# Placement of the MoBA head stages in the step plan, and the storage type of the GLA level masks

A Trainium2 kernel in Tile, reviewed for correctness before it was run.

## The reference

~~~python
import math
import jax, jax.numpy as jnp
from jax import lax
import numpy as np
D_MODEL = 1024
BATCH = 1
SEQ = 256
DEPTH = 1
MOBA_HEAD_DIM = 64
MOBA_HEADS = (D_MODEL // 2) // MOBA_HEAD_DIM
MOBA_WIDTH = MOBA_HEADS * MOBA_HEAD_DIM
MOBA_BLOCK = 256
MOBA_TOPK = 3
Q_BLOCK = 128
GLA_HEADS = 4
GLA_VAL_DIM = (D_MODEL // 2) // GLA_HEADS
GLA_KEY_DIM = GLA_VAL_DIM // 2
GLA_VWIDTH = GLA_HEADS * GLA_VAL_DIM
GLA_KWIDTH = GLA_HEADS * GLA_KEY_DIM
GLA_GATE_RANK = 16
GLA_GATE_TAU = 16.0
GLA_CHUNK = 64
MIX_WIDTH = MOBA_WIDTH + GLA_VWIDTH
IN_COLS = 3 * MOBA_WIDTH + 2 * GLA_KWIDTH + 2 * GLA_VWIDTH + GLA_GATE_RANK
D_FF = 256 * ((8 * D_MODEL // 3 + 255) // 256)
CONV_WIDTH = 3
ROPE_THETA = 10000.0
EPS = 1e-6
kernel_name = "hymba_moba_gla_convglu"
def rms_norm(x, g):
    xf = x.astype(jnp.float32)
    y = xf * lax.rsqrt(jnp.mean(xf * xf, axis=-1, keepdims=True) + EPS)
    return (y * g.astype(jnp.float32)).astype(x.dtype)
def rope(t, pos):
    hd = t.shape[-1]
    inv_freq = 1.0 / (ROPE_THETA ** (jnp.arange(0, hd, 2, dtype=jnp.float32) / hd))
    ang = pos.astype(jnp.float32)[:, None] * inv_freq[None, :]
    cos = jnp.cos(ang).astype(t.dtype)
    sin = jnp.sin(ang).astype(t.dtype)
    t1, t2 = t[..., : hd // 2], t[..., hd // 2:]
    return jnp.concatenate([t1 * cos - t2 * sin, t2 * cos + t1 * sin], axis=-1)
def moba_attention(q, k, v):
    B, H, S, hd = q.shape
    nb = -(-S // MOBA_BLOCK)
    n_sel = min(MOBA_TOPK, nb)
    pad = nb * MOBA_BLOCK - S
    padw = ((0, 0), (0, 0), (0, pad), (0, 0))
    kp = jnp.pad(k, padw).reshape(B, H, nb, MOBA_BLOCK, hd)
    vp = jnp.pad(v, padw).reshape(B, H, nb, MOBA_BLOCK, hd)
    k_mean = jnp.mean(kp, axis=3)
    q = q * (hd ** -0.5)
    n_qb = S // Q_BLOCK
    gather = jax.vmap(jax.vmap(lambda blocks, idx: blocks[idx]))
    block_ids = jnp.arange(nb)
    def one_query_block(c):
        q0 = c * Q_BLOCK
        qc = lax.dynamic_slice_in_dim(q, q0, Q_BLOCK, axis=2)
        own = q0 // MOBA_BLOCK
        qpos = q0 + jnp.arange(Q_BLOCK)
        gate = jnp.einsum('bhqd,bhnd->bhqn', qc, k_mean).astype(jnp.float32)
        gate = jnp.where((block_ids < own)[None, None, None, :], gate, -jnp.inf)
        top_s, top_i = lax.top_k(gate, n_sel)
        valid = top_s > -jnp.inf
        kg = gather(kp, top_i)
        vg = gather(vp, top_i)
        s_sel = jnp.einsum('bhqd,bhqnkd->bhqnk', qc, kg).astype(jnp.float32)
        s_sel = jnp.where(valid[..., None], s_sel, -jnp.inf)
        s_sel = s_sel.reshape(B, H, Q_BLOCK, n_sel * MOBA_BLOCK)
        k_own = lax.dynamic_index_in_dim(kp, own, axis=2, keepdims=False)
        v_own = lax.dynamic_index_in_dim(vp, own, axis=2, keepdims=False)
        kpos = own * MOBA_BLOCK + jnp.arange(MOBA_BLOCK)
        s_own = jnp.einsum('bhqd,bhkd->bhqk', qc, k_own).astype(jnp.float32)
        s_own = jnp.where(qpos[:, None] >= kpos[None, :], s_own, -jnp.inf)
        p = jax.nn.softmax(jnp.concatenate([s_sel, s_own], axis=-1), axis=-1).astype(v.dtype)
        p_sel = p[..., : n_sel * MOBA_BLOCK].reshape(B, H, Q_BLOCK, n_sel, MOBA_BLOCK)
        p_own = p[..., n_sel * MOBA_BLOCK:]
        return (jnp.einsum('bhqnk,bhqnkd->bhqd', p_sel, vg)
                + jnp.einsum('bhqk,bhkd->bhqd', p_own, v_own))
    out = lax.map(one_query_block, jnp.arange(n_qb))
    return out.transpose(1, 2, 0, 3, 4).reshape(B, H, S, hd)
def gla_attention(q, k, v, log_a):
    B, H, S, dk = q.shape
    dv = v.shape[-1]
    C = GLA_CHUNK
    nc = S // C
    f32 = jnp.float32
    def to_chunks(t):
        return t.astype(f32).reshape(B, H, nc, C, t.shape[-1]).transpose(2, 0, 1, 3, 4)
    qc = to_chunks(q * (dk ** -0.5))
    kc, vc = to_chunks(k), to_chunks(v)
    G = jnp.cumsum(to_chunks(log_a), axis=3)
    causal = jnp.tril(jnp.ones((C, C), dtype=bool))
    def step(state, inp):
        q_, k_, v_, G_ = inp
        diff = G_[:, :, :, None, :] - G_[:, :, None, :, :]
        decay = jnp.exp(jnp.where(causal[None, None, :, :, None], diff, -jnp.inf))
        A = jnp.einsum('bhtd,bhsd,bhtsd->bhts', q_, k_, decay)
        o = (jnp.einsum('bhts,bhsv->bhtv', A, v_)
             + jnp.einsum('bhtd,bhdv->bhtv', q_ * jnp.exp(G_), state))
        G_last = G_[:, :, -1:, :]
        state = (jnp.exp(G_last)[:, :, 0, :, None] * state
                 + jnp.einsum('bhsd,bhsv->bhdv', k_ * jnp.exp(G_last - G_), v_))
        return state, o
    state0 = jnp.zeros((B, H, dk, dv), f32)
    _, o = lax.scan(step, state0, (qc, kc, vc, G))
    return o.transpose(1, 2, 0, 3, 4).reshape(B, H, S, dv)
def causal_dwconv(h, w, b):
    S = h.shape[1]
    hp = jnp.pad(h, ((0, 0), (CONV_WIDTH - 1, 0), (0, 0)))
    return sum(w[j] * hp[:, j:j + S] for j in range(CONV_WIDTH)) + b
def split_heads(t, n_heads):
    B, S, W = t.shape
    return t.reshape(B, S, n_heads, W // n_heads).transpose(0, 2, 1, 3)
def merge_heads(t):
    B, H, S, d = t.shape
    return t.transpose(0, 2, 1, 3).reshape(B, S, H * d)
def setup_inputs(seed: int = 0) -> dict:
    key = jax.random.key(seed)
    ks = jax.random.split(key, 16)
    f32 = jnp.float32
    D, L = D_MODEL, DEPTH
    nrm = lambda k, shape, fan: jax.random.normal(k, shape, f32) * (fan ** -0.5)
    return {
        "x": jax.random.normal(ks[0], (BATCH, SEQ, D), f32),
        "attn_norm_g": 1.0 + 0.02 * jax.random.normal(ks[1], (L, D), f32),
        "w_in": nrm(ks[2], (L, D, IN_COLS), D),
        "w_gate_up": nrm(ks[3], (L, GLA_GATE_RANK, GLA_KWIDTH), GLA_GATE_RANK),
        "b_gate": 0.1 * jax.random.normal(ks[4], (L, GLA_KWIDTH), f32),
        "gla_norm_g": 1.0 + 0.02 * jax.random.normal(ks[5], (L, GLA_HEADS, GLA_VAL_DIM), f32),
        "w_out": nrm(ks[6], (L, MIX_WIDTH, D), MIX_WIDTH),
        "ffn_norm_g": 1.0 + 0.02 * jax.random.normal(ks[7], (L, D), f32),
        "w_ffn_up": nrm(ks[8], (L, D, 2 * D_FF), D),
        "conv_w": nrm(ks[9], (L, CONV_WIDTH, 2 * D_FF), CONV_WIDTH),
        "conv_b": 0.02 * jax.random.normal(ks[10], (L, 2 * D_FF), f32),
        "w_ffn_down": nrm(ks[11], (L, D_FF, D), D_FF),
        "final_norm_g": 1.0 + 0.02 * jax.random.normal(ks[12], (D,), f32),
    }
def reference(x, attn_norm_g, w_in, w_gate_up, b_gate, gla_norm_g, w_out,
              ffn_norm_g, w_ffn_up, conv_w, conv_b, w_ffn_down, final_norm_g):
    B, S, _ = x.shape
    pos = jnp.arange(S)
    o_mq = 0
    o_mk = o_mq + MOBA_WIDTH
    o_mv = o_mk + MOBA_WIDTH
    o_gq = o_mv + MOBA_WIDTH
    o_gk = o_gq + GLA_KWIDTH
    o_gv = o_gk + GLA_KWIDTH
    o_gr = o_gv + GLA_VWIDTH
    o_gg = o_gr + GLA_VWIDTH
    for l in range(DEPTH):
        xn = rms_norm(x, attn_norm_g[l])
        proj = xn @ w_in[l]
        mq = rope(split_heads(proj[..., o_mq:o_mk], MOBA_HEADS), pos)
        mk = rope(split_heads(proj[..., o_mk:o_mv], MOBA_HEADS), pos)
        mv = split_heads(proj[..., o_mv:o_gq], MOBA_HEADS)
        y_moba = merge_heads(moba_attention(mq, mk, mv))
        gq = split_heads(proj[..., o_gq:o_gk], GLA_HEADS)
        gk = split_heads(proj[..., o_gk:o_gv], GLA_HEADS)
        gv = split_heads(proj[..., o_gv:o_gr], GLA_HEADS)
        gr = proj[..., o_gr:o_gg]
        gate_lr = proj[..., o_gg:]
        log_a = jax.nn.log_sigmoid((gate_lr @ w_gate_up[l] + b_gate[l]).astype(jnp.float32)) / GLA_GATE_TAU
        og = gla_attention(gq, gk, gv, split_heads(log_a, GLA_HEADS))
        og = og * lax.rsqrt(jnp.mean(og * og, axis=-1, keepdims=True) + EPS)
        og = og * gla_norm_g[l].astype(jnp.float32)[None, :, None, :]
        y_gla = merge_heads(og).astype(x.dtype) * jax.nn.silu(gr)
        x = x + jnp.concatenate([y_moba, y_gla], axis=-1) @ w_out[l]
        hn = rms_norm(x, ffn_norm_g[l])
        h = causal_dwconv(hn @ w_ffn_up[l], conv_w[l], conv_b[l])
        h_gate, h_val = h[..., :D_FF], h[..., D_FF:]
        x = x + (jax.nn.silu(h_gate) * h_val) @ w_ffn_down[l]
    return rms_norm(x, final_norm_g)
_drawn_inputs = setup_inputs
def setup_inputs(seed=0):
    import zlib
    import numpy as np
    out = dict(_drawn_inputs(seed))
    spreads = {}
    factors = {'attn_norm_g': 2.83,
     'b_gate': 3.184,
     'gla_norm_g': 6.462,
     'ffn_norm_g': 4.105,
     'conv_b': 4.192,
     'final_norm_g': 2.892}
    for name, (base, spread) in spreads.items():
        noise = np.random.default_rng([zlib.crc32(name.encode()), seed]).standard_normal(out[name].shape)
        drawn = base * np.exp(spread * noise) if base else spread * noise
        out[name] = __import__('jax').numpy.asarray(drawn.astype(out[name].dtype))
    for name, factor in factors.items():
        out[name] = (out[name] * factor).astype(out[name].dtype)
    return out
~~~

## The kernel before

This version read memory that it had not written, or went out of bounds:

~~~text
RuntimeError: Attempt to read data for sbuf tensor mh_94 (id: 18) accessed memory that's uninitialized
~~~

~~~python
import math
from contextlib import ExitStack
import numpy as np
import concourse.bass as bass
import concourse.tile as tile
from concourse import mybir
from concourse._compat import with_exitstack
F32 = mybir.dt.float32
F32R = mybir.dt.float32r
U8 = mybir.dt.uint8
I32 = mybir.dt.int32
AF = mybir.ActivationFunctionType
ALU = mybir.AluOpType
D = 1024
S = 256
KT = 8
HM, HD = 8, 64
HG, DK, DV = 4, 64, 128
RANK = 16
TAU = 16.0
DFF = 2816
NP = DFF // 128
EPS = 1e-6
NG = 256 + RANK + 256
LEVELS = [64, 32, 16, 8, 4, 2, 1]
P_AG, P_FG, P_BG, P_CW, P_CB = 0, 8, 16, 18, 18 + 3 * 2 * NP
NPAR = P_CB + 2 * NP
@with_exitstack
def trunk_kernel(ctx: ExitStack, tc: tile.TileContext, xT_d, x_d, wG_d, w5_d, wo_d, up_d, dn_d,
                 par_d, gla_g_d, fin_g_d, wgu_d, cos_d, sin_d, causal_d, lvl_d, ident_d, out_d):
    nc = tc.nc
    V, A, T, DMA = nc.vector, nc.scalar, nc.tensor, nc.sync
    ctx.enter_context(tc.manual_schedule())
    const = ctx.enter_context(tc.tile_pool(name="const", bufs=1))
    ring = ctx.enter_context(tc.tile_pool(name="ring", bufs=1))
    main = ctx.enter_context(tc.tile_pool(name="main", bufs=1))
    ps_acc = ctx.enter_context(tc.tile_pool(name="ps_acc", bufs=4, space=bass.MemoryType.PSUM))
    ps_att = ctx.enter_context(tc.tile_pool(name="ps_att", bufs=4, space=bass.MemoryType.PSUM))
    def acc():
        return ps_acc.tile([128, 512], F32, name="acc")
    def att():
        return ps_att.tile([128, 512], F32, name="att")
    par = const.tile([128, NPAR], F32, name="par")
    nc.gpsimd.dma_start(par, par_d)
    cos = const.tile([128, 2, HD], F32, name="cos")
    sin = const.tile([128, 2, HD], F32, name="sin")
    causal = const.tile([128, 128], F32, name="causal")
    lvl = const.tile([128, len(LEVELS), 64], U8, name="lvl")
    ident = const.tile([128, 128], F32, name="ident")
    wgu = const.tile([RANK, 256], F32, name="wgu")
    ones = const.tile([128, 128], F32, name="ones")
    resets = const.tile([128, 512], F32, name="resets")
    for dst, src in ((ident, ident_d), (cos, cos_d), (sin, sin_d), (wgu, wgu_d), (lvl, lvl_d),
                     (causal, causal_d)):
        nc.gpsimd.dma_start(dst, src)
    nc.gpsimd.memset(ones, 1.0)
    nc.gpsimd.memset(resets, 1.0)
    nc.gpsimd.memset(resets.rearrange("p (n t) -> p n t", t=128)[:, :, 0:1], 0.0)
    RAW, SPL = 3, 3
    class Slot:
        def __init__(self, src, n):
            self.src, self.n = src, n
        def load(self):
            self.raw = ring.tile([128, 2112], F32, name="raw", bufs=RAW)
            DMA.dma_start(self.raw[:, :self.n], self.src)
        def alloc(self):
            self.hi = ring.tile([128, 2112], F32R, name="hi", bufs=SPL)
            self.lo = ring.tile([128, 2112], F32R, name="lo", bufs=SPL)
        def split(self, a, b):
            A.activation(self.hi[:, a:b], self.raw[:, a:b], AF.Copy)
            V.tensor_sub(self.lo[:, a:b], self.raw[:, a:b], self.hi[:, a:b])
            if b == self.n:
                load_next()
        def view(self, w):
            k = self.n // w
            return (self.hi[:, :self.n].rearrange("p (k w) -> p k w", k=k),
                    self.lo[:, :self.n].rearrange("p (k w) -> p k w", k=k))
    def mm3(out, sh, sl, mh, ml, first, last, **kw):
        T.matmul(out, sh, mh, start=first, stop=False, **kw)
        T.matmul(out, sh, ml, start=False, stop=False, **kw)
        T.matmul(out, sl, mh, start=False, stop=last, **kw)
    slots = []
    first_use = []
    for s in range(4):
        slots.append(Slot(wG_d[:, 2 * s:2 * s + 2, :].rearrange("p k w -> p (k w)"), 2 * NG))
        first_use.append(2 * s)
    for g in range(5):
        for h in range(2):
            slots.append(Slot(w5_d[g, h], 2048))
            first_use.append(8 * (g + 1) + 4 * h)
    for kh in range(2):
        for jg in range(2):
            slots.append(Slot(wo_d[kh, jg], 2048))
            first_use.append(48 + 8 * kh + 4 * jg)
    ups = []
    for i in range(NP):
        ups.append(Slot(up_d[i], 2048))
    xnat = Slot(x_d.rearrange("p a d -> p (a d)"), 2048)
    items = slots[:4] + [xnat] + slots[4:] + ups
    nload = [0]
    def load_next():
        if nload[0] < len(items):
            items[nload[0]].load()
            nload[0] += 1
    xT = main.tile([128, KT, S], F32, name="xT")
    ah = main.tile([128, KT, S], F32R, name="ah", tag="ah")
    al = main.tile([128, KT, S], F32R, name="al", tag="al")
    mh = main.tile([128, KT, S], F32R, name="mh")
    ml = main.tile([128, KT, S], F32R, name="ml")
    rsx = main.tile([128, 8], F32, name="rsx")
    slots[0].raw = ring.tile([128, 2112], F32, name="raw", bufs=RAW)
    for k in range(2):
        DMA.dma_start(xT[:, k], xT_d[:, k])
        DMA.dma_start(slots[0].raw[:, k * NG:(k + 1) * NG], wG_d[:, k])
    nload[0] = 1
    for s in range(1, 3):
        DMA.dma_start(xT[:, 2 * s:2 * s + 2], xT_d[:, 2 * s:2 * s + 2])
        load_next()
    DMA.dma_start(xT[:, 6:8], xT_d[:, 6:8])
    def xsplit(k):
        A.activation(ah[:, k], xT[:, k], AF.Copy, scale=par[:, P_AG + k:P_AG + k + 1])
        V.scalar_tensor_tensor(al[:, k], xT[:, k], par[:, P_AG + k:P_AG + k + 1], ah[:, k],
                               op0=ALU.mult, op1=ALU.subtract)
    def rsqrt(r, ss, n, tmp):
        v, t = tmp
        V.tensor_scalar(v, ss, 1.0 / n, EPS, op0=ALU.mult, op1=ALU.add)
        V.tensor_scalar(t.bitcast(I32), v.bitcast(I32), 1, None, op0=ALU.logical_shift_right)
        V.tensor_scalar(r.bitcast(I32), t.bitcast(I32), -1.0, float(0x5F3759DF),
                        op0=ALU.mult, op1=ALU.add)
        for _ in range(3):
            V.tensor_mul(t, r, r)
            V.scalar_tensor_tensor(t, t, -0.5, v, op0=ALU.mult, op1=ALU.mult)
            V.scalar_tensor_tensor(r, t, 1.5, r, op0=ALU.add, op1=ALU.mult)
    ap_ = ctx.enter_context(ExitStack())
    at = ap_.enter_context(tc.tile_pool(name="attn", bufs=1))
    gqk = at.tile([128, 2, NG], F32, name="gqk")
    gqT = at.tile([128, 2, S], F32, name="gqT")
    gkT = at.tile([128, 2, S], F32, name="gkT")
    Gc = at.tile([128, 512], F32, name="Gc")
    AT = at.tile([128, 8, 128], F32, name="AT")
    AT01 = at.tile([128, 4, 128], F32, name="AT01")
    lrT = at.tile([RANK, S], F32, name="lrT")
    kts = [at.tile([128, 512], F32, name=f"kt{i}") for i in range(2)]
    qts = [at.tile([128, 4, 2, 64], F32, name=f"qt{i}") for i in range(2)]
    qt128 = at.tile([128, 2, 2, 128], F32, name="qt128")
    for i in range(2):
        nc.gpsimd.memset(kts[i], 0.0)
        nc.gpsimd.memset(qts[i], 0.0)
    nc.gpsimd.memset(qt128, 0.0)
    cosr = at.tile([128, 2, HD], F32, name="cosr")
    sinr = at.tile([128, 2, HD], F32, name="sinr")
    mqT = at.tile([128, 4, S], F32, name="mqT")
    mkT = at.tile([128, 4, S], F32, name="mkT")
    mv = at.tile([128, 2, 512], F32, name="mv")
    gv = at.tile([128, 2, 512], F32, name="gv")
    gr = at.tile([128, 2, 512], F32, name="gr")
    glag = at.tile([128, 512], F32, name="glag")
    nc.gpsimd.dma_start(glag, gla_g_d)
    sm = at.tile([128, 64], F32, name="sm")
    def rstd(tt):
        return rsx[:, tt:tt + 1]
    st = {}
    def xnorm():
        for tt in range(2):
            sl = xnat.raw[:, tt * D:(tt + 1) * D]
            A.activation(sl, sl, AF.Square, accum_out=rsx[:, 2 + tt:3 + tt])
        load_next()
        rsqrt(rsx[:, 0:2], rsx[:, 2:4], D, (rsx[:, 4:6], rsx[:, 6:8]))
        for tt in range(2):
            V.tensor_scalar(cosr[:, tt], cos[:, tt], rstd(tt), None, op0=ALU.mult)
            V.tensor_scalar(sinr[:, tt], sin[:, tt], rstd(tt), None, op0=ALU.mult)
    def g_evac(tt):
        a, b = st["G"][tt]
        A.activation(gqk[:, tt, 0:272], a[:, :272], AF.Copy, scale=rstd(tt))
        A.activation(gqk[:, tt, 272:528], b[:, :256], AF.Copy, scale=rstd(tt))
    def g_transpose_lr():
        p = att()
        for tt in range(2):
            T.transpose(p[:RANK, tt * 128:(tt + 1) * 128], gqk[:, tt, 256:272], ident)
        A.activation(lrT, p[:RANK, :S], AF.Copy)
    def g_transpose(which):
        p = att()
        o, dst, sc = ((0, gqT, DK ** -0.5), (272, gkT, 1.0))[which]
        for pr in range(2):
            for tt in range(2):
                c = pr * S + tt * 128
                T.transpose(p[:, c:c + 128], gqk[:, tt, o + pr * 128:o + (pr + 1) * 128], ident)
        A.activation(dst.rearrange("p a t -> p (a t)"), p, AF.Copy, scale=sc)
    def g_diag():
        dgp = at.tile([128, 2, 256], F32, name="e", bufs=2)
        V.scalar_tensor_tensor(dgp, gqk[:, :, 0:256], DK ** -0.5, gqk[:, :, 272:528],
                               op0=ALU.mult, op1=ALU.mult)
        dg = at.tile([128, 2, 2, 2], F32, name="dg")
        for tt in range(2):
            V.tensor_reduce(dg[:, :, tt, :], dgp[:, tt].rearrange("p (a h d) -> p a h d", a=2, h=2),
                            axis=mybir.AxisListType.X, op=ALU.add)
        V.tensor_tensor(AT, ident[:, None, :].to_broadcast([128, 8, 128]),
                        dg.rearrange("p a b c -> p (a b c)")[:, :, None].to_broadcast([128, 8, 128]),
                        op=ALU.mult)
    def g_gate_mm():
        p = att()
        for pr in range(2):
            T.matmul(p[:, pr * S:(pr + 1) * S], wgu[:, pr * 128:(pr + 1) * 128], lrT,
                     start=True, stop=True)
        st["z"] = p
    def g_gate():
        z = st["z"]
        e = at.tile([128, 512], F32, name="e", bufs=2)
        mn = at.tile([128, 512], F32, name="d", bufs=2)
        for pr in range(2):
            b = par[:, P_BG + pr:P_BG + pr + 1]
            A.activation(e[:, pr * S:(pr + 1) * S], z[:, pr * S:(pr + 1) * S], AF.Abs, bias=b)
            V.tensor_scalar(mn[:, pr * S:(pr + 1) * S], z[:, pr * S:(pr + 1) * S], b, 0.0,
                            op0=ALU.add, op1=ALU.min)
        A.activation(e, e, AF.Exp, scale=-1.0)
        A.activation(e, e, AF.Ln, bias=1.0)
        st["mn"], st["ln"] = mn, e
    def g_scan():
        la = at.tile([128, 512], F32, name="d", bufs=2)
        V.tensor_sub(la, st["mn"], st["ln"])
        V.tensor_tensor_scan(Gc, resets, la, 0.0, op0=ALU.mult, op1=ALU.add)
    lv = {}
    def lvl_a(l):
        b = LEVELS[l]
        d = at.tile([128, 512], F32, name="d", bufs=2)
        e = at.tile([128, 512], F32, name="e", bufs=2)
        dv = d.rearrange("p (n two b) -> p n two b", two=2, b=b)
        gvw = Gc.rearrange("p (n two b) -> p n two b", two=2, b=b)
        n = 256 // b
        piv = gvw[:, :, 0, b - 1:b]
        pb = piv.to_broadcast([128, n, b])
        V.tensor_sub(dv[:, :, 0, :], pb, gvw[:, :, 0, :])
        V.tensor_sub(dv[:, :, 1, :], gvw[:, :, 1, :], pb)
        A.activation(e, d, AF.Exp, scale=1.0 / TAU)
        lv[l] = e
    def lvl_b(l):
        b = LEVELS[l]
        e = lv[l]
        kt, qt = kts[l % 2], qts[l % 2]
        def blk(x):
            return x.rearrange("p (n two b) -> p n two b", two=2, b=b)
        gk_ = gkT.rearrange("p a t -> p (a t)")
        gq_ = gqT.rearrange("p a t -> p (a t)")
        V.tensor_mul(blk(kt)[:, :, 0, :], blk(gk_)[:, :, 0, :], blk(e)[:, :, 0, :])
        for h in range(2):
            ps = slice(64 * h, 64 * h + 64)
            o = qt[ps, :, h, :].rearrange("p g (n b) -> p g n b", b=b)
            q_ = gq_[ps].rearrange("p (g n two b) -> p g n two b", g=4, two=2, b=b)[:, :, :, 1, :]
            e_ = e[ps].rearrange("p (g n two b) -> p g n two b", g=4, two=2, b=b)[:, :, :, 1, :]
            V.tensor_mul(o, q_, e_)
    def lvl_c(l):
        kt, qt = kts[l % 2], qts[l % 2]
        p = att()
        for g in range(4):
            T.matmul(p[:, g * 128:(g + 1) * 128], kt[:, g * 128:(g + 1) * 128],
                     qt[:, g].rearrange("p h t -> p (h t)"), start=True, stop=True)
        st["lv", l] = p
    def lvl_d_(l):
        b = LEVELS[l]
        n = 64 // b
        p = st["lv", l]
        o = AT.rearrange("p i (n two b) -> p i n two b", two=2, b=b)[:, :, :, 1, :]
        m = lvl[:, l].rearrange("p (n b) -> p n b", b=b)[:, None].to_broadcast([128, 8, n, b])
        V.copy_predicated(o, m, p.rearrange("p (i n b) -> p i n b", i=8, b=b))
    def l128_a():
        d = at.tile([128, 2, 128], F32, name="d", bufs=2)
        e = at.tile([128, 2, 2, 128], F32, name="e", bufs=2)
        G4 = Gc.rearrange("p (a b t) -> p a b t", a=2, b=2)
        V.tensor_sub(d, G4[:, :, 0, 127:128].to_broadcast([128, 2, 128]), G4[:, :, 0, :])
        A.activation(e[:, 0], d, AF.Exp, scale=1.0 / TAU)
        A.activation(e[:, 1], G4[:, :, 1, :], AF.Exp, scale=1.0 / TAU)
        lv["128"] = e
    def l128_b():
        e = lv["128"]
        kt = kts[1].rearrange("p (a t) -> p a t", a=4)
        V.tensor_mul(kt[:, 0:2], gkT[:, :, 0:128], e[:, 0])
        for h in range(2):
            ps = slice(64 * h, 64 * h + 64)
            V.tensor_mul(qt128[ps, :, h, :], gqT[ps, :, 128:256], e[ps, 1])
    def l128_c():
        p = att()
        for pr in range(2):
            T.matmul(p[:, pr * 256:(pr + 1) * 256], kts[1][:, pr * 128:(pr + 1) * 128],
                     qt128[:, pr].rearrange("p h t -> p (h t)"), start=True, stop=True)
        A.activation(AT01.rearrange("p a t -> p (a t)"), p, AF.Copy)
    def gv_evac(tt):
        A.activation(gv[:, tt], st["gv"][tt], AF.Copy, scale=rstd(tt))
    def gr_evac(tt):
        A.activation(gr[:, tt], st["r"][tt], AF.Silu, scale=rstd(tt))
    def gr_gain(tt):
        V.tensor_mul(gr[:, tt], gr[:, tt], glag)
    def g_av(tt):
        p = att()
        for h in range(HG):
            pr, hh = divmod(h, 2)
            o = p[:, h * DV:(h + 1) * DV]
            vs = slice(h * DV, (h + 1) * DV)
            if tt == 1:
                T.matmul(o, AT01[:, pr * 2 + hh], gv[:, 0, vs], start=True, stop=False)
            T.matmul(o, AT[:, (pr * 2 + tt) * 2 + hh], gv[:, tt, vs], start=(tt == 0), stop=True)
        st["o", tt] = p
    def g_norm(tt):
        p = st["o", tt]
        c = 16 * tt
        jk = at.tile([128, 512], F32, name="e", bufs=2)
        for h in range(HG):
            A.activation(jk[:, h * DV:(h + 1) * DV], p[:, h * DV:(h + 1) * DV], AF.Square,
                         accum_out=sm[:, c + h:c + h + 1])
        rsqrt(sm[:, c + 4:c + 8], sm[:, c:c + 4], DV, (sm[:, c + 8:c + 12], sm[:, c + 12:c + 16]))
        y = at.tile([128, 512], F32, name="d", bufs=2)
        for h in range(HG):
            hs = slice(h * DV, (h + 1) * DV)
            V.scalar_tensor_tensor(y[:, hs], p[:, hs], sm[:, c + 4 + h:c + 5 + h], gr[:, tt, hs],
                                   op0=ALU.mult, op1=ALU.mult)
        st["y", tt] = y
    def g_out(tt):
        p = att()
        y = st["y", tt]
        for h in range(HG):
            T.transpose(p[:, h * 128:(h + 1) * 128], y[:, h * 128:(h + 1) * 128], ident)
        pv = p.rearrange("p (h t) -> p h t", h=4)
        ts = slice(tt * 128, (tt + 1) * 128)
        A.activation(mh[:, 4:8, ts], pv, AF.Copy)
        V.tensor_sub(ml[:, 4:8, ts], pv, mh[:, 4:8, ts])
    def rope(which, tt):
        p = st["qk"[which]][tt]
        pv = p.rearrange("p (h two i) -> p h two i", h=HM, two=2)
        t1 = at.tile([128, 512], F32, name="t1", bufs=1)
        t2 = at.tile([128, 512], F32, name="t2", bufs=1)
        qn = at.tile([128, 512], F32, name="qn", bufs=2)
        V.tensor_tensor(t1.rearrange("p (h d) -> p h d", h=HM), p.rearrange("p (h d) -> p h d", h=HM),
                        cosr[:, tt][:, None, :].to_broadcast([128, HM, HD]), op=ALU.mult)
        t2v = t2.rearrange("p (h two i) -> p h two i", h=HM, two=2)
        for s in range(2):
            V.tensor_tensor(t2v[:, :, s, :], pv[:, :, 1 - s, :],
                            sinr[:, tt, 32 * s:32 * s + 32][:, None, :].to_broadcast([128, HM, 32]),
                            op=ALU.mult)
        V.tensor_add(qn, t1, t2)
        st["rope", which, tt] = qn
    def rope_t(which, tt):
        qn = st["rope", which, tt]
        p = att()
        for pr in range(4):
            T.transpose(p[:, pr * 128:(pr + 1) * 128], qn[:, pr * 128:(pr + 1) * 128], ident)
        dst = (mqT, mkT)[which]
        A.activation(dst[:, :, tt * 128:(tt + 1) * 128], p.rearrange("p (a t) -> p a t", a=4), AF.Copy)
    def mv_evac(tt):
        A.activation(mv[:, tt], st["v"][tt], AF.Copy, scale=rstd(tt))
    def m_scores(h):
        pr, hh = divmod(h, 2)
        ps = slice(64 * hh, 64 * hh + 64)
        p = att()
        T.matmul(p[:, 0:128], mqT[ps, pr, 0:128], mkT[ps, pr, 0:128], start=True, stop=True)
        T.matmul(p[:, 128:384], mqT[ps, pr, 128:256], mkT[ps, pr, :], start=True, stop=True)
        st["s", h] = p
    def m_softmax1(h):
        p = st["s", h]
        blk = p[:, :384].rearrange("p (c s) -> p c s", c=3)[:, 0:3:2, :]
        V.tensor_tensor(blk, blk, causal[:, None, :].to_broadcast([128, 2, 128]), op=ALU.add)
        mx = at.tile([128, 8], F32, name="mx", bufs=4)
        V.tensor_reduce(mx[:, 0:1], p[:, 0:128], axis=mybir.AxisListType.X, op=ALU.max)
        V.tensor_reduce(mx[:, 1:2], p[:, 128:384], axis=mybir.AxisListType.X, op=ALU.max)
        V.tensor_scalar(mx[:, 2:4], mx[:, 0:2], -(HD ** -0.5), None, op0=ALU.mult)
        pe = at.tile([128, 384], F32, name="pe", bufs=3)
        for i, (a, b) in enumerate(((0, 128), (128, 384))):
            A.activation(pe[:, a:b], p[:, a:b], AF.Exp, bias=mx[:, 2 + i:3 + i], scale=HD ** -0.5,
                         accum_out=mx[:, 4 + i:5 + i])
        st["mx", h], st["pe", h] = mx, pe
    def m_softmax2(h):
        mx, pe = st["mx", h], st["pe", h]
        V.reciprocal(mx[:, 6:8], mx[:, 4:6])
        for i, (a, b) in enumerate(((0, 128), (128, 384))):
            V.tensor_scalar(pe[:, a:b], pe[:, a:b], mx[:, 6 + i:7 + i], None, op0=ALU.mult)
    def m_pt(h):
        p = att()
        pe = st["pe", h]
        for c in range(3):
            T.transpose(p[:, c * 128:(c + 1) * 128], pe[:, c * 128:(c + 1) * 128], ident)
        pt = at.tile([128, 384], F32, name="pt", bufs=3)
        A.activation(pt, p[:, :384], AF.Copy)
        st["pt", h] = pt
    def m_av(pr):
        p = att()
        for hh in range(2):
            h = 2 * pr + hh
            pt = st["pt", h]
            o = p[64 * hh:64 * hh + 64, :S]
            vs = slice(64 * h, 64 * h + 64)
            T.matmul(o, mv[:, 0, vs], pt[:, 0:256], start=True, stop=False)
            T.matmul(p[64 * hh:64 * hh + 64, 128:256], mv[:, 1, vs], pt[:, 256:384],
                     start=False, stop=True)
        A.activation(mh[:, pr], p[:, :S], AF.Copy)
        V.tensor_sub(ml[:, pr], p[:, :S], mh[:, pr])
    plan = {}
    def on(q, f, *a):
        plan.setdefault(q, []).append((f, a))
    for k in range(1, KT):
        on(k - 1, xsplit, k)
    on(5, xnorm)
    on(8, g_evac, 0)
    on(8, g_evac, 1)
    on(10, g_transpose_lr)
    on(10, g_transpose, 0)
    on(11, g_transpose, 1)
    on(11, g_diag)
    on(12, g_gate_mm)
    on(12, g_gate)
    on(14, g_scan)
    for l in range(7):
        b = 16 + 3 * l
        on(b, lvl_a, l)
        on(b + 2, lvl_b, l)
        on(b + 4, lvl_c, l)
        on(b + 6, lvl_d_, l)
    on(37, l128_a)
    on(38, l128_b)
    on(40, l128_c)
    for tt in range(2):
        on(16 + 2 * tt, rope, 0, tt)
        on(19 + tt, rope_t, 0, tt)
        on(24 + 2 * tt, rope, 1, tt)
        on(27 + tt, rope_t, 1, tt)
        on(32, mv_evac, tt)
        on(40, gv_evac, tt)
        on(48, gr_evac, tt)
        on(49, gr_gain, tt)
    for h in range(HM):
        b = 30 + 2 * h
        on(b, m_scores, h)
        on(b + 1, m_softmax1, h)
        on(b + 2, m_softmax2, h)
        on(b + 4, m_pt, h)
        if h % 2:
            on(b + 5, m_av, h // 2)
    on(46, g_av, 0)
    on(47, g_av, 1)
    for tt in range(2):
        on(49 + tt, g_norm, tt)
        on(52 + tt, g_out, tt)
    LOOK = 7
    for n, sl in enumerate(slots[1:], 1):
        q0 = first_use[n]
        qa = max(0, q0 - LOOK)
        if n >= SPL:
            qa = max(qa, first_use[n - SPL + 1])
        on(qa, sl.alloc)
        on(qa, sl.split, 0, sl.n // 2)
        on(qa + (2 if q0 - qa > 4 else 1), sl.split, sl.n // 2, sl.n)
    slots[0].alloc()
    xsplit(0)
    slots[0].split(0, NG)
    slots[0].split(NG, 2 * NG)
    def emit(q):
        for f, a in plan.get(q, []):
            f(*a)
    names = ["G", "q", "k", "v", "gv", "r"]
    for q in range(48):
        g, k = divmod(q, 8)
        emit(q)
        if k == 0:
            if g == 0:
                st["G"] = [(acc(), att()) for _ in range(2)]
            else:
                st[names[g]] = [acc() for _ in range(2)]
        if g == 0:
            h_, l_ = slots[k // 2].view(NG)
            kk = k % 2
        else:
            h_, l_ = slots[4 + 2 * (g - 1) + k // 4].view(512)
            kk = k % 4
        for tt in range(2):
            sh = ah[:, k, tt * 128:(tt + 1) * 128]
            sl = al[:, k, tt * 128:(tt + 1) * 128]
            if g == 0:
                a, b = st["G"][tt]
                parts = ((a[:, :272], 0, 272), (b[:, :256], 272, 528))
            else:
                parts = ((st[names[g]][tt], 0, 512),)
            for o, c0, c1 in parts:
                mm3(o, sh, sl, h_[:, kk, c0:c1], l_[:, kk, c0:c1], k == 0, k == KT - 1)
    hh_ = main.tile([128, KT, S], F32R, name="hh", tag="ah")
    hl_ = main.tile([128, KT, S], F32R, name="hl", tag="al")
    wacc = [acc() for _ in range(4)]
    sq = {}
    for q in range(48, 64):
        ph, j = divmod(q - 48, 8)
        emit(q)
        o = wacc[j // 2][:, (j % 2) * S:(j % 2 + 1) * S]
        h_, l_ = slots[14 + 2 * ph + j // 4].view(512)
        cs = slice((j % 4) * 128, (j % 4 + 1) * 128)
        for kk in range(4):
            k = 4 * ph + kk
            mm3(o, h_[:, kk, cs], l_[:, kk, cs], mh[:, k], ml[:, k],
                ph == 0 and kk == 0 and j % 2 == 0, ph == 1 and kk == 3, skip_group_check=True)
        if ph == 1:
            if j == 0:
                ap_.close()
                ff = ctx.enter_context(tc.tile_pool(name="ffn", bufs=1, reuse_waits="tile"))
                sqs = ff.tile([128, KT, S], F32, name="sqs", tag="big")
                for n in range(2):
                    ups[n].alloc()
            hT = xT
            V.tensor_add(hT[:, j], o, xT[:, j])
            A.activation(hh_[:, j], hT[:, j], AF.Copy, scale=par[:, P_FG + j:P_FG + j + 1])
            V.scalar_tensor_tensor(hl_[:, j], hT[:, j], par[:, P_FG + j:P_FG + j + 1], hh_[:, j],
                                   op0=ALU.mult, op1=ALU.subtract)
            A.activation(sqs[:, j], hT[:, j], AF.Square)
            if j % 2 == 1:
                n = j // 4
                ups[n].split((j // 2 % 2) * 1024, (j // 2 % 2 + 1) * 1024)
    downs = {}
    def dload(i):
        d = ff.tile([128, D], F32, name="draw", bufs=3)
        DMA.dma_start(d, dn_d[i])
        downs[i] = [d]
    def dsplit(i):
        hi = ff.tile([128, D], F32R, name="dhi", bufs=2)
        lo = ff.tile([128, D], F32R, name="dlo", bufs=2)
        d = downs[i][0]
        A.activation(hi, d, AF.Copy)
        V.tensor_sub(lo, d, hi)
        downs[i] = (hi, lo)
    finb = ff.tile([128, D], F32, name="finb")
    rb = ff.tile([128, S], F32, name="rb")
    hn = ff.tile([128, 2, D], F32, name="hn")
    us = [ff.tile([128, 2, S + 2], F32, name=f"us{i}") for i in range(3)]
    for u in us:
        nc.gpsimd.memset(u[:, :, 0:2], 0.0)
    def ffn_stat():
        s1 = ff.tile([128, S], F32, name="s1")
        V.tensor_reduce(s1, sqs.rearrange("p k t -> p t k"), axis=mybir.AxisListType.X, op=ALU.add)
        p = att()
        for tt in range(2):
            T.matmul(p[:, tt:tt + 1], s1[:, tt * 128:(tt + 1) * 128], ones[:, 0:1], start=True, stop=True)
        rs = ff.tile([128, 8], F32, name="rs")
        rsqrt(rs[:, 0:2], p[:, 0:2], D, (rs[:, 2:4], rs[:, 4:6]))
        p2 = att()
        for tt in range(2):
            T.matmul(p2[:, tt * 128:(tt + 1) * 128], rs[:, tt:tt + 1].to_broadcast([128, 128]), ident,
                     start=True, stop=True)
        A.activation(rb, p2[:, :S], AF.Copy)
    upo, cv, gg = {}, {}, {}
    KORD = [0, 1, 2, 3, 4, 5, 6, 7]
    def up_mm(i, ks, half):
        if i not in upo:
            upo[i] = att()
        h_, l_ = ups[i].view(256)
        o = upo[i][:, half * S:(half + 1) * S]
        for k in ks:
            cs = slice(half * 128, half * 128 + 128)
            mm3(o, h_[:, k, cs], l_[:, k, cs], hh_[:, k], hl_[:, k], k == 0, k == KT - 1)
    def conv_a(i):
        p, u = upo[i], us[i % 3]
        V.tensor_tensor(u[:, :, 2:], p.rearrange("p (a t) -> p a t", a=2),
                        rb[:, None, :].to_broadcast([128, 2, S]), op=ALU.mult)
        c = ff.tile([128, 2, S], F32, name="c", bufs=3)
        for a in range(2):
            m = a * NP + i
            A.activation(c[:, a], u[:, a, 2:], AF.Identity, bias=par[:, P_CB + m:P_CB + m + 1],
                         scale=par[:, P_CW + 2 * 2 * NP + m:P_CW + 2 * 2 * NP + m + 1])
        cv[i] = c
    def conv_b(i):
        c, u = cv[i], us[i % 3]
        for a in range(2):
            m = a * NP + i
            for w in (1, 0):
                wc = P_CW + w * 2 * NP + m
                V.scalar_tensor_tensor(c[:, a], u[:, a, w:w + S], par[:, wc:wc + 1], c[:, a],
                                       op0=ALU.mult, op1=ALU.add)
            if a == 0:
                A.activation(c[:, 0], c[:, 0], AF.Silu)
    def conv_c(i):
        c = cv[i]
        V.tensor_mul(c[:, 0], c[:, 0], c[:, 1])
        gh = ff.tile([128, S], F32R, name="gh", bufs=3)
        gl = ff.tile([128, S], F32R, name="gl", bufs=3)
        A.activation(gh, c[:, 0], AF.Copy)
        V.tensor_sub(gl, c[:, 0], gh)
        gg[i] = (gh, gl)
    dacc = []
    def down_mm(i):
        if not dacc:
            dacc.extend(acc() for _ in range(4))
        gh, gl = gg[i]
        hi, lo = downs[i]
        for tt in range(2):
            ts = slice(tt * 128, (tt + 1) * 128)
            for hf in range(2):
                hs = slice(hf * 512, (hf + 1) * 512)
                mm3(dacc[2 * tt + hf], gh[:, ts], gl[:, ts], hi[:, hs], lo[:, hs], i == 0, i == NP - 1)
    def hn_t(n):
        p = att()
        tt, hf = divmod(n, 2)
        for kk in range(4):
            T.transpose(p[:, kk * 128:(kk + 1) * 128], hT[:, hf * 4 + kk, tt * 128:(tt + 1) * 128], ident)
        A.activation(hn[:, tt, hf * 512:(hf + 1) * 512], p, AF.Copy)
    dload(0)
    dload(1)
    for i in range(NP):
        if i == 1:
            nc.gpsimd.dma_start(finb, fin_g_d)
        if i >= 2 and i < NP:
            dload(i)
        nxt = ups[i + 2] if i + 2 < NP else None
        if i == 0:
            ffn_stat()
        if nxt:
            nxt.alloc()
            nxt.split(0, 1024)
        if i >= 1:
            conv_a(i - 1)
        if nxt:
            nxt.split(1024, 2048)
        if i >= 1:
            conv_b(i - 1)
            dsplit(i - 1)
            conv_c(i - 1)
        up_mm(i, range(KT), 0)
        up_mm(i, range(KT), 1)
        if i >= 2:
            down_mm(i - 2)
        if 3 <= i < 7:
            hn_t(i - 3)
    conv_a(NP - 1)
    conv_b(NP - 1)
    dsplit(NP - 1)
    conv_c(NP - 1)
    down_mm(NP - 2)
    down_mm(NP - 1)
    fin = ff.tile([128, 16], F32, name="fin")
    for tt in range(2):
        y = ff.tile([128, D], F32, name="y", bufs=2)
        c = 8 * tt
        for hf in range(2):
            hs = slice(hf * 512, (hf + 1) * 512)
            V.tensor_add(y[:, hs], dacc[2 * tt + hf], hn[:, tt, hs])
            jk = ff.tile([128, 512], F32, name="jk", bufs=2)
            A.activation(jk, y[:, hs], AF.Square, accum_out=fin[:, c + hf:c + hf + 1])
        V.tensor_add(fin[:, c + 2:c + 3], fin[:, c:c + 1], fin[:, c + 1:c + 2])
        rsqrt(fin[:, c + 3:c + 4], fin[:, c + 2:c + 3], D, (fin[:, c + 4:c + 5], fin[:, c + 5:c + 6]))
        for hf in range(2):
            hs = slice(hf * 512, (hf + 1) * 512)
            V.scalar_tensor_tensor(y[:, hs], y[:, hs], fin[:, c + 3:c + 4], finb[:, hs],
                                   op0=ALU.mult, op1=ALU.mult)
            DMA.dma_start(out_d[tt * 128:(tt + 1) * 128, hs], y[:, hs])
def _layout(inputs):
    a = {k: np.asarray(v) for k, v in inputs.items()}
    x = a["x"][0]
    w = a["w_in"][0]
    f = np.ascontiguousarray
    def ktile(m):
        return m.reshape(-1, 128, m.shape[1]).transpose(1, 0, 2)
    xT = f(ktile(x.T))
    xn = f(x.reshape(2, 128, D).transpose(1, 0, 2))
    wG = f(ktile(np.concatenate([w[:, 1536:1792], w[:, 3072:3088], w[:, 1792:2048]], axis=1)))
    w5 = np.stack([w[:, c:c + 512].reshape(2, 4, 128, 512).transpose(0, 2, 1, 3).reshape(2, 128, 2048)
                   for c in (0, 512, 1024, 2048, 2560)])
    wo = a["w_out"][0].reshape(2, 4, 128, 2, 512).transpose(0, 3, 2, 1, 4).reshape(2, 2, 128, 2048)
    up = a["w_ffn_up"][0].reshape(8, 128, 2, NP, 128).transpose(3, 1, 0, 2, 4).reshape(NP, 128, 2048)
    dn = a["w_ffn_down"][0].reshape(NP, 128, D)
    cols = [a["attn_norm_g"][0].reshape(8, 128), a["ffn_norm_g"][0].reshape(8, 128),
            a["b_gate"][0].reshape(2, 128)]
    cols += [a["conv_w"][0, j].reshape(2 * NP, 128) for j in range(3)]
    cols += [a["conv_b"][0].reshape(2 * NP, 128)]
    par = f(np.concatenate(cols, axis=0).T)
    gla_g = f(np.broadcast_to(a["gla_norm_g"][0].reshape(1, 512), (128, 512)))
    fin_g = f(np.broadcast_to(a["final_norm_g"].reshape(1, D), (128, D)))
    inv = (1.0 / (np.float32(10000.0) ** (np.arange(0, HD, 2, dtype=np.float32) / np.float32(HD)))).astype(np.float32)
    ang = np.arange(S, dtype=np.float32)[:, None] * inv[None, :]
    c32, s32 = np.cos(ang.astype(np.float64)), np.sin(ang.astype(np.float64))
    cos = np.concatenate([c32, c32], axis=1).astype(np.float32).reshape(2, 128, HD).transpose(1, 0, 2)
    sin = np.concatenate([-s32, s32], axis=1).astype(np.float32).reshape(2, 128, HD).transpose(1, 0, 2)
    i = np.arange(128)
    causal = np.where(i[:, None] >= i[None, :], 0.0, -1e30).astype(np.float32)
    lvl = np.zeros((128, len(LEVELS), 64), np.uint8)
    j = np.arange(64)
    for n, b in enumerate(LEVELS):
        lvl[:, n] = (i[:, None] // b) == (2 * (j // b))[None, :]
    return {"xT": xT, "x": xn, "wG": wG, "w5": f(w5), "wo": f(wo), "up": f(up), "dn": f(dn),
            "par": par, "gla_g": gla_g, "fin_g": fin_g, "wgu": f(a["w_gate_up"][0]),
            "cos": f(cos), "sin": f(sin), "causal": causal, "lvl": lvl,
            "ident": np.eye(128, dtype=np.float32)}
def kernel(**inputs):
    import concourse.bacc as _bacc
    from concourse.bass_utils import run_bass_kernel_spmd as _run
    nc = _bacc.Bacc("TRN2", target_bir_lowering=False, num_devices=1)
    arrays, args = {}, []
    for name, a in _layout(inputs).items():
        arrays[f"in_{name}"] = a
        args.append(nc.dram_tensor(f"in_{name}", a.shape, mybir.dt.from_np(a.dtype),
                                   kind="ExternalInput").ap())
    args.append(nc.dram_tensor("out_y", (S, D), F32, kind="ExternalOutput").ap())
    with tile.TileContext(nc) as tc:
        trunk_kernel(tc, *args)
    r = _run(nc, [arrays], core_ids=[0])
    return r.results[0]["out_y"].reshape(1, S, D)
~~~

## The change

The revision packs the eight MoBA heads into an earlier stretch of the 48 projection steps, starting at step 29 with the last one starting at 42. All four head pairs of `mh` and `ml` are then in place before the output projection starts at step 48. The GLA level masks are stored as fp32 0/1 and handed to `copy_predicated` as an int32 view instead of a uint8 tile. The arithmetic of both attention branches and of the FFN is unchanged.

~~~diff
--- before.py
+++ after.py
@@ -6,9 +6,8 @@
 from concourse import mybir
 from concourse._compat import with_exitstack
 F32 = mybir.dt.float32
 F32R = mybir.dt.float32r
-U8 = mybir.dt.uint8
 I32 = mybir.dt.int32
 AF = mybir.ActivationFunctionType
 ALU = mybir.AluOpType
 D = 1024
@@ -44,9 +43,9 @@
     nc.gpsimd.dma_start(par, par_d)
     cos = const.tile([128, 2, HD], F32, name="cos")
     sin = const.tile([128, 2, HD], F32, name="sin")
     causal = const.tile([128, 128], F32, name="causal")
-    lvl = const.tile([128, len(LEVELS), 64], U8, name="lvl")
+    lvl = const.tile([128, len(LEVELS), 64], F32, name="lvl")
     ident = const.tile([128, 128], F32, name="ident")
     wgu = const.tile([RANK, 256], F32, name="wgu")
     ones = const.tile([128, 128], F32, name="ones")
     resets = const.tile([128, 512], F32, name="resets")
@@ -259,9 +258,9 @@
         b = LEVELS[l]
         n = 64 // b
         p = st["lv", l]
         o = AT.rearrange("p i (n two b) -> p i n two b", two=2, b=b)[:, :, :, 1, :]
-        m = lvl[:, l].rearrange("p (n b) -> p n b", b=b)[:, None].to_broadcast([128, 8, n, b])
+        m = lvl[:, l].bitcast(I32).rearrange("p (n b) -> p n b", b=b)[:, None].to_broadcast([128, 8, n, b])
         V.copy_predicated(o, m, p.rearrange("p (i n b) -> p i n b", i=8, b=b))
     def l128_a():
         d = at.tile([128, 2, 128], F32, name="d", bufs=2)
         e = at.tile([128, 2, 2, 128], F32, name="e", bufs=2)
@@ -424,9 +423,9 @@
         on(40, gv_evac, tt)
         on(48, gr_evac, tt)
         on(49, gr_gain, tt)
     for h in range(HM):
-        b = 30 + 2 * h
+        b = 29 + 13 * h // 7
         on(b, m_scores, h)
         on(b + 1, m_softmax1, h)
         on(b + 2, m_softmax2, h)
         on(b + 4, m_pt, h)
@@ -671,9 +670,9 @@
     cos = np.concatenate([c32, c32], axis=1).astype(np.float32).reshape(2, 128, HD).transpose(1, 0, 2)
     sin = np.concatenate([-s32, s32], axis=1).astype(np.float32).reshape(2, 128, HD).transpose(1, 0, 2)
     i = np.arange(128)
     causal = np.where(i[:, None] >= i[None, :], 0.0, -1e30).astype(np.float32)
-    lvl = np.zeros((128, len(LEVELS), 64), np.uint8)
+    lvl = np.zeros((128, len(LEVELS), 64), np.float32)
     j = np.arange(64)
     for n, b in enumerate(LEVELS):
         lvl[:, n] = (i[:, None] // b) == (2 * (j // b))[None, :]
     return {"xT": xT, "x": xn, "wG": wG, "w5": f(w5), "wo": f(wo), "up": f(up), "dn": f(dn),
~~~

## The check

The check is the build for the chip, then a run in the instruction-level simulator with its race detector on. The run must end, and the outputs must be finite and agree with the reference within bounds. The ways it can end:

A. it passes
B. a data race: two accesses to the same memory (SBUF, PSUM or DRAM) that nothing orders, a PSUM bank conflict among them
C. a semaphore race: a wait that different increments can meet, or an increment or clear that is not ordered with a wait and can change what the wait sees
D. deadlock or hang: instructions wait on each other for ever, whether the build finds the cycle, the simulator stops, or the run times out
E. NaN or inf turns up in an output or on the way
F. wrong values: finite, but they differ from the reference by more than the check allows
G. a read of memory that was never written or still holds another tile's data, or an access out of bounds
H. the build refuses the kernel: no space, an operand or instruction that the hardware rules do not allow, or a check of the builder such as low-precision accumulation
I. the chip stops the program with an error

## The review, before the run

**The earlier read of `mh`.** Step 48 reads `mh[:, k]` for k = 0..3.
- The old `b = 30 + 2 * h` put `m_av(3)` at 44 + 5 = 49, one step late.
- `29 + 13 * h // 7` gives 29, 30, 32, 34, 36, 38, 40, 42. `m_av` now falls at 35, 39, 43 and 47, and `emit(q)` runs before the matmuls of step q. `mh[:, 0:4]` and `ml[:, 0:4]` are complete before step 48.
- `g_out` fills `mh[:, 4:8]` at 52 and 53; the first read is at 56.

**Inputs of the earlier stages.** `m_scores(0)` at 29 needs both halves of `mqT` and `mkT`. `rope_t(1, tt)` runs at 27 and 28. `m_av(0)` at 35 needs `mv`, evacuated at 32.

**PSUM `att`, four slots.** The new order was traced with L = level, S = scores, P = transposed probabilities.
- L3 (29) is followed by S0 and S1 and is read at 31, before L4 (32).
- L4 is followed by S2, P0 and P1. `lvl_d_(4)` at 34 is emitted before P1 and S3.
- L5 (35) is followed by `m_av(0)`, P2 and S4; it is read at 37, before L6 (38).
- L6 is followed by P3, S5 and `m_av(1)`. At 40 `lvl_d_(6)` was registered before `l128_c`.
- The `g_av` outputs (46, 47) have only `m_av(3)` between them and are read at 49 and 50.

Every reuse comes after the old tile's last read in program order, so no slot cycle appears.

**SBUF rings.**
- `pe` (3 slots): head h+3 starts at 35, 37, 39, 41, 43, after reads at 33, 34, 36, 38, 40.
- `pt` (3 slots): `pt3` at 38 follows `m_av(0)` at 35, and `pt5` at 42 follows `m_av(1)` at 39.
- `mx` (4 slots) lives one step per head.

**PSUM `acc`.** `wacc` is created before `gr_evac` at 48. The r slots are first rewritten at j = 4 (step 52), after both evacuations.

**Written bits in `wacc`.** Only even j starts a group. The Trainium skill's PSUM page says such a start clears the bits of the whole bank over the written quadrants. The first write of odd j therefore overwrites.

**Masks.**
- fp32 1.0 viewed as int32 is 0x3F800000, nonzero; 0.0 is zero. The view keeps element size and the `[128, 8, n, b]` shape.
- Input array, DRAM tensor and SBUF tile are all fp32, so the DMA does not cast.
- Stale keys left in `kts` by earlier levels fall where the mask is zero.
- Whether the builder accepts an int32 mask, and whether the simulator tests for nonzero, is the one new operand question.

**Space.** `lvl` grows from 448 to 1792 bytes per partition. `const` is about 8.2 KB, `ring` 76.0 KB, `main` 41.0 KB and `ffn` 82.1 KB: about 207,300 bytes at the peak. The attention phase needs about 202,600. The Trainium skill's SBUF page gives about 208 KiB usable, or 212,992 bytes, so more than 5 KB is left.

**Second half, which the previous run may not have reached.**
- `ap_.close()` at 56 follows every attention stage.
- `ups[1]` is first written at 61; its ring slot was last read at 59.
- `dhi` and `dlo` with two slots: `dsplit(i - 1)` takes the slot of i − 3, whose `down_mm` ran one trip earlier.
- The pad columns of `us` are zeroed once and never overwritten.
- `hl_`, `sqs` and `rb` are written before they are read.

**Races.** No manual semaphores exist; dependencies come from tile accesses. `g_gate` reads `z` from two engines in one bank, which same-tile bank tracking orders. That code is unchanged.

**Numerics.** With S = 256 there is one MoBA block, so causal attention alone is right. GLA exponents are all non-positive. The three-term fp32r products are unchanged.

**Least trusted place:** `lvl[:, l].bitcast(I32)` as the predicate, then the tail after step 48.

A 0.81, B 0.03, C 0.01, D 0.03, E 0.01, F 0.04, G 0.03, H 0.03, I 0.01

Forecast: A.

## The result

The version passed the check.

## Why

**The late pair of heads.** The earlier version stopped on a read of `mh_94` before it was written. Its plan explains this.
- `b = 30 + 2 * h` gave head 7 the value 44, and `on(b + 5, m_av, h // 2)` put `m_av(3)` at step 49.
- Step 48 already runs `mm3(...)` on `mh[:, k]` for k = 0..3, and only `m_av(3)` writes `mh[:, 3]`.
- Waits follow from the order in which the code issues the accesses. A read issued before its write gets no wait on it.

**Why the new plan is in time.** `b = 29 + 13 * h // 7` gives 29, 30, 32, 34, 36, 38, 40, 42, so `m_av` runs at 35, 39, 43 and 47.
- A last `b` of 43 would also have put `m_av(3)` in time, at step 48, because `emit(q)` precedes the matmuls of its step. A last `b` of 44 brings the old fault back.
- There is a limit at the front as well. `m_scores(0)` reads all 256 columns of `mkT`, and `rope_t(1, 1)` fills the second half at step 28. A start at 27 would have read unwritten columns.

**PSUM slots of `att`.** Moving the heads changes how their tiles interleave with the GLA levels.
- The tightest place is step 40. The level-6 product is made at 38, and the next three tiles are head 3's transpose, head 5's scores and `m_av(1)`.
- `l128_c` makes the next tile, at step 40. `lvl_d_(6)` reads that product in the same step and is registered first, in the loop above `on(40, l128_c)`.

**SBUF rings.** `pe` has three slots: head 3 first writes at step 35, and head 0 is last read at 33. `pt` also has three: head 7 writes at 46, and head 4 is read at 43.

**The mask.** 1.0 viewed as int32 is 0x3F800000 and 0.0 is 0, so a nonzero test gives the same choice as before. Tile, host array and view agree at 64 four-byte elements. With the tile left as `U8`, its 64 bytes per level would make only 16 int32 words, and the split at b = 64 would not fit.

**What stays open.** Two changes were made together and no run separates them. The plan arithmetic accounts for the old error without the mask. In the old version the uint8 `copy_predicated` calls feed `g_av`, which stands ahead of step 48 on TensorE. They therefore raised no error, but that run never compared their values. Whether the uint8 mask gives right values is not run. The size of the error margin is not shown.

## On a chip

A simulator pass does not show that the chip's `copy_predicated` treats an int32 mask with a PSUM source as the simulator does; nothing shown settles that.

## The review in hindsight

The forecast was right. The deciding step came first: the review set "`m_av` now falls at 35, 39, 43 and 47" against "`emit(q)` runs before the matmuls of step q", having traced the old failure to `m_av(3)` at 49. It then asked what the earlier start could break, and checked `mkT`, `mv`, the `att` slots and the `pe` and `pt` rings with step numbers. Those counts hold when redone.

It left the int32 predicate as the least trusted place. That was fair, because the earlier run used a uint8 mask and says nothing about the int32 view. The review could have added that the uint8 copies stand before the failing read through `g_av`. That would have shown that `copy_predicated` with this layout and a PSUM source already built and ran, leaving only the mask's dtype and the values in question.

## What to carry to other kernels

In a kernel that issues its stages from a step table, write down for each buffer the step of its last write and the step of its first read, and settle whether a step's stages come before or after its main matmuls. A read issued ahead of its write gets no wait on it. Here the simulator reported an unwritten read, but a buffer that already held values would have given old ones. When stages are moved earlier, check the other end too: the inputs they now read sooner, and every ring whose tiles interleave in a new order, including the order of registration within one step.
